# A change to a kernel

A Trainium2 kernel in Tile. Each change is traced through the code before it is run; then its result is given, and at the end why.

## The inputs

From the reference program:

~~~python
D_MODEL = 1024
BATCH = 1
SEQ = 1024
DEPTH = 1
CHUNK = 64
Q_BLOCK = 128
HEAD_DIM = 64
FOX_HEADS = 8
SB_HEADS = 8
FOX_WIDTH = FOX_HEADS * HEAD_DIM
SB_WIDTH = SB_HEADS * HEAD_DIM
MIX_WIDTH = FOX_WIDTH + SB_WIDTH
IN_SPLITS = (FOX_WIDTH, FOX_WIDTH, FOX_WIDTH, FOX_WIDTH, FOX_HEADS,
             SB_WIDTH, SB_WIDTH, SB_WIDTH, SB_WIDTH)
IN_WIDTH = 4 * FOX_WIDTH + FOX_HEADS + 4 * SB_WIDTH
DEEPNORM_ALPHA = (2.0 * DEPTH) ** 0.25
DEEPNORM_BETA = (8.0 * DEPTH) ** -0.25
LN_EPS = 1e-5
kernel_name = "hybrid_fox_stickbreaking_deepnorm_adaln"
_drawn_inputs = setup_inputs
def setup_inputs(seed: int = 0) -> dict:
    key = jax.random.key(seed)
    ks = jax.random.split(key, 16)
    x = jax.random.normal(ks[0], (BATCH, SEQ, D_MODEL), jnp.float32)
    c = jax.random.normal(ks[1], (BATCH, D_MODEL), jnp.float32)
    w_ada = jax.random.normal(ks[2], (DEPTH, D_MODEL, 3 * D_MODEL), jnp.float32) * (0.5 * D_MODEL ** -0.5)
    b_ada = 0.02 * jax.random.normal(ks[3], (DEPTH, 3 * D_MODEL), jnp.float32)
    col_scale = []
    for idx, w in enumerate(IN_SPLITS):
        is_value = idx in (2, 6)
        col_scale.append(jnp.full((w,), DEEPNORM_BETA if is_value else 1.0, jnp.float32))
    col_scale = jnp.concatenate(col_scale)
    w_in = jax.random.normal(ks[4], (DEPTH, D_MODEL, IN_WIDTH), jnp.float32) * (D_MODEL ** -0.5) * col_scale
    b_f = 2.0 + 0.5 * jax.random.normal(ks[5], (DEPTH, FOX_HEADS), jnp.float32)
    w_out = jax.random.normal(ks[6], (DEPTH, MIX_WIDTH, D_MODEL), jnp.float32) * (MIX_WIDTH ** -0.5) * DEEPNORM_BETA
    ln_g = 1.0 + 0.02 * jax.random.normal(ks[7], (DEPTH, D_MODEL), jnp.float32)
    ln_b = 0.02 * jax.random.normal(ks[8], (DEPTH, D_MODEL), jnp.float32)
    return {"x": x, "c": c, "w_ada": w_ada, "b_ada": b_ada, "w_in": w_in, "b_f": b_f,
            "w_out": w_out, "ln_g": ln_g, "ln_b": ln_b}
def setup_inputs(seed=0):
    import zlib
    import numpy as np
    out = dict(_drawn_inputs(seed))
    spreads = {}
    factors = {'b_ada': 8.0, 'b_f': 64.0, 'ln_g': 8.19, 'ln_b': 8.56}
    for name, (base, spread) in spreads.items():
        noise = np.random.default_rng([zlib.crc32(name.encode()), seed]).standard_normal(out[name].shape)
        drawn = base * np.exp(spread * noise) if base else spread * noise
        out[name] = __import__('jax').numpy.asarray(drawn.astype(out[name].dtype))
    for name, factor in factors.items():
        out[name] = (out[name] * factor).astype(out[name].dtype)
    return out
~~~

## The kernel

This version passes the check below.

~~~python
from contextlib import ExitStack
import concourse.bass as bass
import concourse.tile as tile
from concourse import mybir
from concourse.masks import make_identity
from concourse._compat import with_exitstack
F32 = mybir.dt.float32
F32R = mybir.dt.float32r
AF = mybir.ActivationFunctionType
ALU = mybir.AluOpType
P = 128
SEQ = 1024
D = 1024
NB = 8
NPAIR = 8
HD = 64
EPS = 1e-5
ALPHA = 2.0 ** 0.25
SCALE = HD ** -0.5
MASKED = -1.0e30
BIG = 3.0e38
@with_exitstack
def tile_hybrid_layer(
    ctx: ExitStack,
    tc: tile.TileContext,
    x: bass.AP,
    c_t: bass.AP,
    b_ss: bass.AP,
    b_gate: bass.AP,
    w_ss: bass.AP,
    w_gate: bass.AP,
    w_qkg: bass.AP,
    w_vf: bass.AP,
    w_v: bass.AP,
    b_f: bass.AP,
    w_out: bass.AP,
    ln_g: bass.AP,
    ln_b: bass.AP,
    out: bass.AP,
):
    nc = tc.nc
    cp = ctx.enter_context(tc.tile_pool(name="const", bufs=1))
    sb = ctx.enter_context(tc.tile_pool(name="sb", bufs=1))
    ps = ctx.enter_context(tc.tile_pool(name="ps", bufs=1, space=bass.MemoryType.PSUM))
    dr = ctx.enter_context(tc.tile_pool(name="dr", bufs=1, space=bass.MemoryType.DRAM))
    def big(tag, bufs, name, dt=F32, shape=None):
        return sb.tile(shape or [P, 1024], dt, tag=tag, bufs=bufs, name=name)
    def att_tile(name, dt=F32):
        return big("att", 6, name, dt)
    def pt_tile(which, name, dt=F32R, shape=None):
        return big("pth" if which == 0 else "ptl", 3, name, dt, shape)
    def acc_tile(name):
        return ps.tile([P, 512], F32, tag="acc", bufs=2, name=name)
    def pv_tile(name, other=False):
        return ps.tile([P, 512], F32, tag="fl" if other else "pv", bufs=1, name=name)
    def t_tile(name):
        return ps.tile([P, 512], F32, tag="T", bufs=2, name=name)
    def s_tile(name):
        return ps.tile([P, 2, 512], F32, tag="S", bufs=1, name=name)
    RING = 5
    WARM = (1, 1, 0, 0, 0)
    NORM_ON = {6: nc.vector, 7: nc.vector}
    FROW = 12
    SPACE = 5
    GATE = 3
    CASTS_FIRST = (2, 7)
    def after(*instructions):
        stack = ExitStack()
        for i in instructions:
            stack.enter_context(tc.issue_after(i.ins))
        return stack
    ident = cp.tile([P, P], F32, tag="ident", name="ident")
    make_identity(nc, ident)
    causal = cp.tile([P, P], F32, tag="causal", name="causal")
    nc.gpsimd.memset(causal, 0.0)
    nc.gpsimd.affine_select(out=causal, in_=causal, pattern=[[-1, P]], base=0,
                            channel_multiplier=1, compare_op=ALU.is_ge, fill=MASKED)
    ones = cp.tile([P, 1], F32, tag="ones", name="ones")
    nc.gpsimd.memset(ones, 1.0)
    half = cp.tile([P, 1], F32R, tag="half", name="half")
    nc.gpsimd.memset(half.bitcast(F32), 0.5)
    qz = [[cp.tile([P, P], F32R, tag=f"qz{h}{b}", name=f"qz{h}{b}") for b in range(2)] for h in range(2)]
    for h in range(2):
        for t in qz[h]:
            nc.gpsimd.memset(t.bitcast(F32), 0.0)
    gate = cp.tile([P, D], F32, tag="gate", name="gate")
    mhalf = cp.tile([P, 1], F32, tag="mhalf", name="mhalf")
    nc.gpsimd.memset(mhalf, -0.5)
    y_dr = dr.tile([NPAIR, P, SEQ], F32, tag="y_dr", name="y_dr")
    wo_dr = dr.tile([2, NPAIR, P, D], F32, tag="wo_dr", name="wo_dr")
    f_dr = dr.tile([8, SEQ], F32, tag="f_dr", name="f_dr")
    def raw_tile(name):
        return sb.tile([P, 528], F32, tag="wraw", bufs=2, name=name)
    def ring_w(key):
        return [sb.tile([P, 528], F32R, tag=tag, bufs=RING, name=f"{tag}_{key}") for tag in ("whi", "wlo")]
    def fetch_w(key, src, n, scale=None, home=None):
        raw = raw_tile(f"raw_{key}")[:, :n]
        nc.sync.dma_start(raw, src)
        if scale is not None:
            nc.gpsimd.tensor_tensor(raw, raw, scale, op=ALU.mult)
        hi, lo = home or ring_w(key)
        nc.gpsimd.tensor_scalar(hi[:, :n], raw, 1.0, 1.0, op0=ALU.mult, op1=ALU.mult)
        nc.gpsimd.tensor_tensor(lo[:, :n], raw, hi.bitcast(F32)[:, :n], op=ALU.subtract)
        return hi, lo
    def fetch_half(p, m, h):
        return fetch_w(f"{p}_{m}_{h}", w_qkg[p, m, h], 512)
    def fetch_m(p, m):
        return [fetch_half(p, m, h) for h in range(2)]
    E = mybir.EngineType
    start_order = tc.manual_schedule(engines={E.PE, E.SP})
    start_order.__enter__()
    c_sb = cp.tile([P, NB], F32, tag="c_sb", name="c_sb")
    nc.scalar.dma_start(c_sb, c_t)
    xt, wss_sb = [], []
    def load_x(t):
        xi = att_tile(f"x_{t}") if t < 6 else pt_tile(0, f"x_{t}", F32)
        nc.sync.dma_start(xi, x[t * P:(t + 1) * P, :])
        xt.append(xi)
    def load_ss(kb):
        t = sb.tile([P, 2, D], F32, tag="v", bufs=3, name=f"wss_{kb}")
        for a in ((0, 1), (1, 2)):
            nc.sync.dma_start(t[:, a[0]:a[1], :], w_ss[kb, :, a[0]:a[1], :])
        wss_sb.append(t)
    bss_sb = cp.tile([P, NB, 2], F32, tag="bss", name="bss_sb")
    cm = cp.tile([P, NB], F32, tag="cm", name="cm")
    sc = cp.tile([P, NB], F32, tag="sc", name="sc")
    nc.scalar.activation(cm, c_sb, AF.Sigmoid)
    nc.gpsimd.tensor_tensor(sc, cm, c_sb, op=ALU.mult)
    sc_all = s_tile("sc_all")
    for kt in range(NB):
        nc.tensor.matmul(sc_all[:, kt // 4, kt % 4 * P:][:, :P], sc[:, kt:kt + 1].to_broadcast([P, P]), ident,
                         start=True, stop=True)
    powed, joined = [None], {}
    def ln_finish(st, name, with_eps=False):
        mv = sb.tile([P, 2], F32, tag="mv", bufs=3, name=f"mv_{name}")
        joined["last"] = nc.vector.bn_aggr(mv, st)
        rs = sb.tile([P, 2], F32, tag="rs", bufs=3, name=f"rs_{name}")
        var = mv[:, 1:2]
        if not with_eps:
            var = rs[:, 0:1]
            nc.gpsimd.tensor_scalar_add(var, mv[:, 1:2], EPS)
        powed[0] = nc.gpsimd.tensor_tensor(rs[:, 0:1], var, mhalf, op=ALU.pow)
        return mv, rs
    def ln_stats(src, name):
        st = sb.tile([P, 3, 6], F32, tag="st", bufs=3, name=f"st_{name}")[:, :2, :]
        nc.vector.bn_stats(st[:, 0, :], src[:, 0:512])
        nc.vector.bn_stats(st[:, 1, :], src[:, 512:1024])
        return ln_finish(st, name)
    u_hi = [big(f"u{kb}", 1, f"uh_{kb}", F32R) for kb in range(NB)]
    u_lo = [big(f"v{kb}", 1, f"ul_{kb}", F32R) for kb in range(NB)]
    modc = cp.tile([P, NB, 2], F32, tag="modc", name="modc")
    norm = {}
    def norm_stats(t):
        mv, rs = norm[t] = ln_stats(xt[t], f"a{t}")
        joined[t] = joined.pop("last")
        if t not in NORM_ON:
            nc.gpsimd.tensor_scalar(rs[:, 1:2], mv[:, 0:1], rs[:, 0:1], -1.0, op0=ALU.mult, op1=ALU.mult)
    def norm_x(t, a=0, b=D):
        mv, rs = norm[t]
        xs = xt[t][:, a:b]
        if t in NORM_ON:
            return NORM_ON[t].tensor_scalar(xs, xs, mv[:, 0:1], rs[:, 0:1], op0=ALU.subtract, op1=ALU.mult)
        return nc.scalar.activation(xs, xs, AF.Identity, scale=rs[:, 0:1], bias=rs[:, 1:2])
    def mod_term(kb, i):
        w = wss_sb[kb][:, i, :].rearrange("p (a b) -> p a b", a=2)
        return nc.vector.tensor_tensor_reduce(out=w, in0=sc_all, in1=w, op0=ALU.mult, op1=ALU.add, scale=1.0,
                                              scalar=bss_sb[:, kb, i:i + 1], accum_out=modc[:, kb, i:i + 1])
    xT = {}
    def u_turn(kb, a=0, b=512, tp=None, tiles=None):
        tp = xT[kb, a] = tp or t_tile(f"xT_{kb}_{a}")
        for t in tiles or range(a // P, b // P):
            nc.tensor.transpose(tp[:, t * P - a:t * P - a + P], xt[t][:, kb * P:(kb + 1) * P], ident)
    def u_high(kb, a=0, b=512):
        return nc.scalar.activation(u_hi[kb][:, a:b], xT[kb, a][:, :b - a], AF.Identity,
                                    scale=modc[:, kb, 0:1], bias=modc[:, kb, 1:2])
    def u_full(kb, a=0, b=512):
        full = xT[kb, a][:, :b - a]
        return nc.scalar.activation(full, full, AF.Identity, scale=modc[:, kb, 0:1], bias=modc[:, kb, 1:2])
    def u_round(kb, a=0, b=512):
        u_high(kb, a, b)
        return u_full(kb, a, b)
    def u_rest(kb, a=0, b=512):
        return nc.vector.tensor_tensor(u_lo[kb][:, a:b], xT.pop((kb, a))[:, :b - a],
                                       u_hi[kb].bitcast(F32)[:, a:b], op=ALU.subtract)
    def evac_q(p, ch, acc, qst, heads):
        s = slice(ch * 512, ch * 512 + 512)
        for h in heads:
            r = slice(h * HD, h * HD + HD)
            o = slice((1 - h) * HD, (1 - h) * HD + HD)
            nc.scalar.activation(qst[h][r, s], acc[r, :], AF.Copy, scale=SCALE)
            nc.vector.scalar_tensor_tensor(qst[h][o, s], acc[r, :], SCALE, qst[h].bitcast(F32)[r, s],
                                           op0=ALU.mult, op1=ALU.subtract)
    def evac_k(p, ch, acc, kst, klo, heads):
        s = slice(ch * 512, ch * 512 + 512)
        for h in heads:
            r = slice(h * HD, h * HD + HD)
            o = slice((1 - h) * HD, (1 - h) * HD + HD)
            first = nc.scalar.copy(kst[h][r, s], acc[r, :])
            kf = kst[h].bitcast(F32)
            nc.sync.dma_start(kf[o, s], kf[r, s])
            if p not in CASTS_FIRST:
                last = nc.vector.tensor_tensor(klo[r, s], acc[r, :], kf[r, s], op=ALU.subtract)
        if p in CASTS_FIRST:
            for h in heads:
                r = slice(h * HD, h * HD + HD)
                last = nc.vector.tensor_tensor(klo[r, s], acc[r, :], kst[h].bitcast(F32)[r, s], op=ALU.subtract)
        return first, last
    def evac_g(p, ch, acc, sg):
        s = slice(ch * 512, ch * 512 + 512)
        nc.scalar.activation(sg[:, s], acc, AF.Tanh, scale=0.5)
        nc.vector.scalar_tensor_tensor(sg[:, s], sg[:, s], 1.0, acc, op0=ALU.add, op1=ALU.mult)
    def m_step(acc, tiles, kt, ch):
        hi, lo = tiles[kt // 4]
        c = slice((kt % 4) * P, (kt % 4) * P + P)
        s = slice(ch * 512, ch * 512 + 512)
        nc.tensor.matmul(acc, hi[:, c], u_hi[kt][:, s], start=(kt == 0), stop=False)
        nc.tensor.matmul(acc, hi[:, c], u_lo[kt][:, s], start=False, stop=False)
        nc.tensor.matmul(acc, lo[:, c], u_hi[kt][:, s], start=False, stop=(kt == NB - 1))
    qst, kst, klo, sgt, vt = {}, {}, {}, {}, {}
    def make_q(p):
        qst[p] = [big("q", 4, f"q_{p}_{h}", F32R) for h in range(2)]
    def make_k(p):
        kst[p] = [big("k", 4, f"k_{p}_{h}", F32R) for h in range(2)]
        klo[p] = big("kl", 2, f"kl_{p}", F32R)
    def make_g(p):
        sgt[p] = big("sg", 2, f"sg_{p}")
    def evac_m(p, m, ch, acc, heads=(0, 1)):
        if m == 0:
            evac_q(p, ch, acc, qst[p], heads)
        elif m == 1:
            return evac_k(p, ch, acc, kst[p], klo[p], heads)
        else:
            evac_g(p, ch, acc, sgt[p])
    def gen_m(p, m):
        tiles = fetch_m(p, m)
        yield
        (make_q, make_k, make_g)[m](p)
        for ch in ((1, 0) if m == 2 and p >= 4 else (0, 1)):
            acc = acc_tile(f"m_{p}_{m}_{ch}")
            for kt in range(NB):
                m_step(acc, tiles, kt, ch)
                if kt == NB - 1:
                    evac_m(p, m, ch, acc)
                if kt % 2 == 1:
                    yield
    fsb = cp.tile([P, 8, NB], F32, tag="fsb", name="fsb")
    flf = cp.tile([P, 1 + 8 * NB], F32, tag="flf", name="flf")
    nc.gpsimd.memset(flf[:, 0:1], 0.0)
    later = cp.tile([P, 8, NB], F32, tag="later", name="later")
    nc.gpsimd.memset(later, 1.0)
    nc.gpsimd.memset(later[:, :, 0:1], 0.0)
    def make_v(g):
        for p in (2 * g, 2 * g + 1):
            vt[p] = sb.tile([P, NB, 256], F32R, tag="v", bufs=3, name=f"v_{p}")
    v_last = []
    def v_tile(g, t, acc, quarters):
        n = 264 if g == 1 else 256
        ts_ = slice(t * P, (t + 1) * P)
        for kt in range(NB):
            hi, lo = quarters[kt // 2]
            s = slice((kt % 2) * n, (kt % 2) * n + n)
            nc.tensor.matmul(acc[:, :n], u_hi[kt][:, ts_], hi[:, s], start=(kt == 0), stop=False)
            nc.tensor.matmul(acc[:, :n], u_lo[kt][:, ts_], hi[:, s], start=False, stop=False)
            nc.tensor.matmul(acc[:, :n], u_hi[kt][:, ts_], lo[:, s], start=False, stop=(kt == NB - 1))
            if kt == 3:
                yield
        for i in range(2):
            v4 = vt[2 * g + i].rearrange("p t (x c) -> p t x c", c=HD)
            a4 = acc[:, i * P:(i + 1) * P].rearrange("p (x c) -> p x c", c=HD)
            v_last[:] = [nc.scalar.copy(v4[:, t, 0::2, :], a4),
                         nc.vector.tensor_tensor(v4[:, t, 1::2, :], a4, v4.bitcast(F32)[:, t, 0::2, :],
                                                 op=ALU.subtract)]
        if g == 1:
            nc.vector.tensor_tensor(fsb[:, :, t], acc[:, 256:264], bf_sb, op=ALU.add)
        yield
    def gen_v(g, quarters=None, tiles=range(NB)):
        n = 264 if g == 1 else 256
        if quarters is None:
            quarters = []
            for h in range(4):
                src = w_vf[h] if g == 1 else w_v[g - (g > 1), h]
                quarters.append(fetch_w(f"v{g}_{h}", src, 2 * n))
        yield
        if g:
            make_v(g)
        for t in tiles:
            yield from v_tile(g, t, acc_tile(f"v_{g}_{t}"), quarters)
    def forget_logs():
        ff = fsb.rearrange("p h t -> p (h t)")
        ab = cp.tile([P, 64], F32, tag="fab", name="fab")
        lf = flf[:, 1:]
        nc.scalar.activation(ab, ff, AF.Abs)
        nc.scalar.activation(ab, ab, AF.Sigmoid)
        nc.scalar.activation(ab, ab, AF.Ln)
        nc.gpsimd.tensor_scalar(ff, ff, 0.0, 1.0, op0=ALU.min, op1=ALU.mult)
        nc.gpsimd.tensor_tensor(lf, ff, ab, op=ALU.add)
        return lf
    def forget_rows(lf):
        scratch = att_tile("fscratch")
        tri, fr = scratch[:, :P], scratch[:64, P:2 * P]
        nc.gpsimd.memset(tri, 1.0)
        nc.gpsimd.affine_select(out=tri, in_=tri, pattern=[[1, P]], base=0,
                                channel_multiplier=-1, compare_op=ALU.is_ge, fill=0.0)
        fp = t_tile("fcum")
        nc.tensor.matmul(fp[:, 64:129], ones.to_broadcast([P, P]), flf, start=True, stop=True)
        nc.tensor.matmul(fp[:, :64], tri, lf, start=True, stop=True)
        pre = fsb.rearrange("p h t -> p (h t)")
        nc.vector.tensor_tensor_scan(pre, fp[:, 64:128], later.rearrange("p h t -> p (h t)"), initial=0.0,
                                     op0=ALU.add, op1=ALU.mult)
        fc = cp.tile([P, 64], F32, tag="fab", name="fc")
        nc.vector.scalar_tensor_tensor(fc, fp[:, :64], -1.0, pre, op0=ALU.mult, op1=ALU.subtract)
        yield
        ft = t_tile("frow")[:64, :P]
        nc.tensor.transpose(ft, fc, ident)
        nc.scalar.copy(fr, ft)
        nc.sync.dma_start(f_dr.rearrange("h (t p) -> (h t) p", p=P), fr)
        yield
    fb = {}
    def load_fb(hh):
        fb[hh] = att_tile(f"fb_{hh}")
        nc.scalar.dma_start(fb[hh], f_dr[hh:hh + 1, :].to_broadcast([P, SEQ]))
    st_w, st_pt = {}, {}
    floor, ps_causal = [], []
    zq = {}
    turn = [0, 0]
    def att_query(u):
        p, h, i = u
        zq[u] = z = qz[h][turn[h] % 2]
        turn[h] += 1
        r = slice(h * HD, h * HD + HD)
        nc.scalar.copy(z[r, :], qst[p][h].bitcast(F32)[r, i * P:i * P + P])
    def att_causal(u):
        p, h, i = u
        if p >= 4:
            f = fb[2 * (p - 4) + h]
            dg = slice(i * P, i * P + P)
            nc.vector.tensor_tensor(f[:, dg], f[:, dg], ps_causal[0][:, :P] if ps_causal else causal, op=ALU.add)
    def att_scores(u, following):
        p, h, i = u
        z = zq.pop(u)
        ke = (i + 1) * P
        ns = 1 if ke <= 512 else 2
        w = ke // ns
        qs = slice(i * P, i * P + P)
        dg = slice(ke - P, ke)
        if p >= 4:
            f = fb[2 * (p - 4) + h]
        S = s_tile(f"S_{p}_{h}_{i}")
        for s in range(ns):
            ks = slice(s * w, s * w + w)
            nc.tensor.matmul(S[:, s, :w], qst[p][h][:, qs], kst[p][h][:, ks], start=True, stop=False)
            nc.tensor.matmul(S[:, s, :w], z, klo[p][:, ks], start=False, stop=True)
        v3 = lambda a: a[:, :ke].rearrange("p (a b) -> p a b", a=ns)
        if p >= 4:
            a = att_tile(f"a_{p}_{h}_{i}")
            nm = sb.tile([P, 1], F32, tag="nm", bufs=4, name=f"nm_{p}_{h}_{i}")
            l = sb.tile([P, 1], F32, tag="l", bufs=4, name=f"l_{p}_{h}_{i}")
            rows = nc.vector.tensor_tensor_reduce(out=v3(a), in0=S[:, :ns, :w], in1=v3(f),
                                           op0=ALU.add, op1=ALU.min, scale=-1.0, scalar=BIG,
                                           accum_out=nm)
            if following:
                with after(rows):
                    att_causal(following)
            nc.scalar.activation(a[:, :ke], a[:, :ke], AF.Exp, scale=-1.0, bias=nm, accum_out=l)
            nc.vector.reciprocal(l, l)
            nc.gpsimd.tensor_scalar(a[:, :ke], a[:, :ke], l, 1.0, op0=ALU.mult, op1=ALU.mult)
            st_w[u] = a
        else:
            kp = att_tile(f"kp_{p}_{h}_{i}")
            be = att_tile(f"be_{p}_{h}_{i}")
            nc.scalar.activation(v3(kp), S[:, :ns, :w], AF.Sigmoid, scale=-1.0)
            nc.scalar.activation(v3(be), S[:, :ns, :w], AF.Sigmoid)
            n = min(ke, 512)
            rv = kp[:, ke - n:ke][:, ::-1]
            scan = nc.vector.tensor_tensor_scan(rv, rv, floor[0][:, 512 - n:][:, ::-1], initial=0.0,
                                                op0=ALU.mult, op1=ALU.max)
            if ke > n:
                rv = kp[:, :ke - n][:, ::-1]
                scan = nc.vector.tensor_tensor_scan(rv, rv, floor[0][:, 0:1].to_broadcast([P, ke - n]),
                                                    initial=kp[:, ke - n:ke - n + 1], op0=ALU.mult, op1=ALU.max)
            with after(scan):
                att_causal(following)
            nc.gpsimd.tensor_tensor(be[:, :ke - 1], be[:, :ke - 1], kp[:, 1:ke], op=ALU.mult)
            nc.gpsimd.memset(be[:, ke - 1:ke], 0.0)
            st_w[u] = be
    def att_transpose(u):
        p, h, i = u
        a = st_w.pop(u)
        j, qo = i // 2, (i % 2) * P
        for g in range((i // 4) + 1):
            n = min(4, i + 1 - 4 * g)
            if (p, h, j, g) not in st_pt:
                st_pt[p, h, j, g] = [pt_tile(x, f"pt{x}_{p}_{h}_{j}_{g}", F32R, [P, 4, 256])
                                     for x in range(2)]
            hi, lo = st_pt[p, h, j, g]
            tp = t_tile(f"T_{p}_{h}_{i}_{g}")
            for b in range(n):
                kb = 4 * g + b
                nc.tensor.transpose(tp[:, b * P:(b + 1) * P], a[:, kb * P:(kb + 1) * P], ident)
            t3 = tp[:, :n * P].rearrange("p (a b) -> p a b", a=n)
            nc.scalar.copy(hi[:, :n, qo:qo + P], t3)
            nc.vector.tensor_tensor(lo[:, :n, qo:qo + P], t3, hi.bitcast(F32)[:, :n, qo:qo + P],
                                    op=ALU.subtract)
    y_last = []
    def att_pv(p, h, j):
        acc = pv_tile(f"pv_{p}_{h}_{j}")
        last = 2 * j + 1
        def product(part, kb, m=P, start=False, stop=False):
            pt = st_pt[p, h, j, kb // 4][part]
            q0 = P if kb == last else 0
            nc.tensor.matmul(acc[:m, q0:256], vt[p][:, kb, h * P:h * P + m], pt[:, kb % 4, q0:],
                             start=start, stop=stop)
        for kb in range(max(1, last - 1)):
            product(0, kb, start=kb == 0)
        product(0, last)
        for kb in range(last - 1):
            product(1, kb, HD)
        product(1, last, HD)
        if j:
            product(1, last - 1, HD)
        product(0 if j else 1, last - 1, stop=True)
        r = slice(h * HD, h * HD + HD)
        o = slice((1 - h) * HD, (1 - h) * HD + HD)
        qs = slice(j * 256, j * 256 + 256)
        ty = sb.tile([P, 512], F32, tag="ty", bufs=2, name=f"ty_{p}_{h}_{j}")
        tm, yt = ty[:, :256], ty[:, 256:]
        nc.scalar.copy(tm[r, :], acc[o, :256])
        nc.vector.tensor_tensor(yt[r, :], acc[r, :256], tm[r, :], op=ALU.add)
        nc.gpsimd.tensor_tensor(yt[r, :], yt[r, :], sgt[p][r, qs], op=ALU.mult)
        if p == NPAIR - 1:
            if not y_last:
                y_last.extend([big("sg", 2, "y7h", F32R), big("kl", 2, "y7l", F32R)])
            yh, yl = y_last
            nc.scalar.copy(yh[r, qs], yt[r, :])
            nc.gpsimd.tensor_tensor(yl[r, qs], yt[r, :], yh.bitcast(F32)[r, qs], op=ALU.subtract)
        else:
            nc.sync.dma_start(y_dr[p, r, qs], yt[r, :])
    def chain(gens):
        for g in gens:
            yield from g
    def beside(main, side):
        for x_ in main:
            next(side, None)
            yield
        for _ in side:
            pass
    START = ((0, 0), (0, 1), (0, 2), (1, 0), (1, 1))
    NW = 4
    xt_early = t_tile("xT_early")
    acc0 = [t_tile("st_q0"), acc_tile("st_k0"), acc_tile("st_g0"), pv_tile("st_q1"), pv_tile("st_k1", True)]
    raw_w, split, split_at, used = {}, {}, {}, [0]
    raws = []
    def start_raw(n):
        if used[0] % 2 == 0:
            raws.append(big("qk"[len(raws) // 4], 4, f"raws_{len(raws)}"))
        a = used[0] % 2 * 512
        used[0] += n
        return raws[-1][:, a:a + n * 512]
    def load_w4(kb, n=1):
        raw = start_raw(n).rearrange("p (m c) -> p m c", m=NW)
        src = w_qkg.rearrange("p m h k c -> (p m) h k c")[0:NW, kb // 4, :, kb % 4 * P:(kb % 4 + n) * P]
        nc.sync.dma_start(raw, src.rearrange("m k c -> k m c"))
        for d in range(n):
            raw_w["k", kb + d] = raw[:, :, d * P:(d + 1) * P]
    def load_w1(h):
        raw = start_raw(1)
        nc.sync.dma_start(raw, w_qkg[START[NW][0], START[NW][1], h])
        raw_w["h", h] = raw.rearrange("p (m c) -> p m c", m=4)
    def start_split(key):
        n = len(split)
        if n < RING:
            hi, lo = ring_w(f"st{n}")
        else:
            home = (pt_tile(1, f"hw_{n}") if n < RING + 3 else pt_tile(0, f"hw_{n}") if n == RING + 3
                    else big("sg", 2, f"hw_{n}", F32R))
            hi, lo = home[:, :512], home[:, 512:]
        split[key] = hi, lo
        h3, l3 = (t[:, :512].rearrange("p (m c) -> p m c", m=4) for t in (hi, lo))
        first = nc.gpsimd.tensor_scalar(h3, raw_w[key], 1.0, 1.0, op0=ALU.mult, op1=ALU.mult) if key == ("k", 0) \
            else nc.scalar.copy(h3, raw_w[key])
        split_at[key] = (first,
                         nc.gpsimd.tensor_tensor(l3, raw_w[key], h3.bitcast(F32), op=ALU.subtract))
    def start_steps(ns, accs, kb, a=0, b=512, parts=(0, 1)):
        s = slice(a, b)
        w = {}
        for n in ns:
            hi, lo = split[("k", kb) if n < NW else ("h", kb // 4)]
            at = n if n < NW else kb % 4
            w[n] = hi[:, at * P:at * P + P], lo[:, at * P:at * P + P]
        if 0 in parts:
            turns = [(n, x) for n in ns for x in range(2)] if kb else [(n, x) for x in range(2) for n in ns]
            for n, x in turns:
                nc.tensor.matmul(accs[n], w[n][x], u_hi[kb][:, s], start=(kb == 0 and x == 0), stop=False)
        if 1 in parts:
            for n in ns:
                nc.tensor.matmul(accs[n], w[n][0], u_lo[kb][:, s], start=False, stop=(kb == NB - 1))
    def busy(n):
        for _ in range(n):
            nc.tensor.matmul(acc0[NW].rearrange("p (a b) -> p a b", a=4), ident,
                             ident.rearrange("p (a b) -> p a b", a=1).to_broadcast([P, 4, P]),
                             start=True, stop=True)
    nc.scalar.dma_start(bss_sb, b_ss)
    for t in range(4):
        load_x(t)
    load_ss(0)
    load_w4(0)
    load_ss(1)
    load_w4(1)
    load_w1(0)
    load_ss(2)
    load_w1(1)
    load_w4(2, 2)
    busy(WARM[0])
    for t in range(4):
        norm_stats(t)
        if t:
            norm_x(t - 1)
        if t == 1:
            nc.gpsimd.tensor_scalar_add(bss_sb[:, :, 0], bss_sb[:, :, 0], 1.0)
    FIRST = 256
    norm_x(3, 0, FIRST)
    for i in range(2):
        mod_term(0, i)
    load_ss(3)
    for t in range(4):
        u_turn(0, tp=xt_early, tiles=(t,))
        busy(WARM[1 + t])
    start_split(("k", 0))
    rounded = u_round(0)
    with after(mod_term(1, 0)):
        rest = u_rest(0)
    with after(rest):
        mod_term(1, 1)
    with after(rounded):
        norm_x(3, FIRST, D)
    start_split(("k", 1))
    load_ss(4)
    load_w4(4, 2)
    for p in range(2):
        make_q(p)
        make_k(p)
    ALL = range(NW + 1)
    v0_w, v0_raw = {}, {}
    spare = big("sg", 2, "v0_w2", F32R)
    v0_home = {2: (spare[:, :512], spare[:, 512:]),
               3: [sb.tile([P, 512], F32R, tag="ty", bufs=2, name=f"v0_w3_{x}") for x in range(2)]}
    def v0_load(n):
        if n == 0:
            home = sb.tile([P, 4, 512], F32R, tag="v", bufs=3, name="v0_home")
            v0_home.update({m: (home[:, 2 * m], home[:, 2 * m + 1]) for m in range(2)})
        v0_raw[n] = start_raw(1)
        nc.sync.dma_start(v0_raw[n], w_v[0, n])
    def v0_split(n):
        hi, lo = v0_w[n] = v0_home[n]
        nc.scalar.copy(hi, v0_raw[n])
        nc.gpsimd.tensor_tensor(lo, v0_raw[n], hi.bitcast(F32), op=ALU.subtract)
    for kb in range(NB):
        last = kb == NB - 1
        if last:
            start_steps(ALL[:2], acc0, kb)
            for n in range(2):
                evac_m(*START[n], 0, acc0[n])
            start_steps(ALL[2:], acc0, kb)
            break
        start_steps(ALL[:4], acc0, kb, parts=(0,))
        u_turn(kb + 1, tp=xt_early if kb else acc0[NW])
        with after(split_at["k", kb + 1][0]):
            high = u_high(kb + 1)
        if kb == 0:
            with after(high):
                start_split(("h", 0))
            high = split_at["h", 0][0]
        with after(high):
            u_full(kb + 1)
        sums = [mod_term(kb + 2, 0)] if kb + 2 < NB else [joined[4]]
        with after(*sums):
            rest = u_rest(kb + 1)
        if kb + 2 < NB:
            with after(rest):
                mod_term(kb + 2, 1)
        if kb == 0:
            start_steps(ALL[:4], acc0, kb, parts=(1,))
        else:
            if kb == 1:
                start_steps(ALL[4:], acc0, 0)
            start_steps(ALL[4:], acc0, kb, parts=(0,))
            start_steps(ALL, acc0, kb, parts=(1,))
        if kb + 2 < NB:
            start_split(("k", kb + 2))
        if kb == 2:
            start_split(("h", 1))
        if kb + 5 < NB:
            load_ss(kb + 5)
            if kb == 0:
                load_w4(6, 2)
        if kb == 2:
            for n in range(2):
                v0_load(n)
            load_x(4)
            for n in range(2, 4):
                v0_load(n)
            for t in range(5, NB):
                load_x(t)
        if kb == 5:
            with after(*split_at["k", NB - 1]):
                for n in range(4):
                    v0_split(n)
            norm_stats(4)
            norm_stats(5)
            norm_x(4)
        if kb == 6:
            with after(rest):
                for t in (6, 7):
                    norm_stats(t)
            make_v(0)
    wg = {}
    def load_gate(kt):
        wg[kt] = att_tile(f"wg_{kt}")
        nc.sync.dma_start(wg[kt], w_gate[kt])
    def gate_term(kt, h):
        s = slice(h * 512, h * 512 + 512)
        if kt == 0:
            nc.gpsimd.tensor_scalar(gate[:, s], wg[kt][:, s], sc[:, 0:1], 1.0, op0=ALU.mult, op1=ALU.mult)
        else:
            nc.gpsimd.tensor_scalar(wg[kt][:, s], wg[kt][:, s], sc[:, kt:kt + 1], 1.0, op0=ALU.mult, op1=ALU.mult)
            nc.gpsimd.tensor_tensor(gate[:, s], gate[:, s], wg[kt][:, s], op=ALU.add)
    def gen_gate():
        parts = [pt_tile(0, f"gate_{x}") for x in range(2)]
        nc.scalar.copy(parts[0], gate)
        nc.gpsimd.tensor_tensor(parts[1], gate, parts[0].bitcast(F32), op=ALU.subtract)
        for _ in range(GATE):
            yield
        for h in range(2):
            s = slice(h * 512, h * 512 + 512)
            gp = t_tile(f"gate_{h}")
            for part in range(2):
                nc.tensor.matmul(gp, half.to_broadcast([P, P]), parts[part][:, s], start=(part == 0), stop=(part == 1))
            nc.vector.scalar_tensor_tensor(gate[:, s], bg[:, s], 0.5, gp, op0=ALU.mult, op1=ALU.add)
            yield
    def late_round(kb):
        u_turn(kb, 512, 1024)
        return u_round(kb, 512, 1024), u_rest(kb, 512, 1024)
    make_g(0)
    late_acc = s_tile("st_late")
    def v_first(t, acc):
        for _ in v_tile(0, t, acc, v0_w):
            pass
    v_first(0, late_acc[:, 0, :])
    with after(*v_last):
        for t in (5, 6, 7):
            norm_x(t)
    v_first(1, t_tile("v_0_1"))
    v_first(2, late_acc[:, 1, :])
    late_round(0)
    rounded = late_round(1)
    v_first(3, acc_tile("v_0_3"))
    acc1 = [late_acc[:, 0, :], late_acc[:, 1, :]]
    evacs = [(2, 0), (3, 0), (3, 1), (4, 0), (4, 1)]
    for kb in range(NB):
        if kb + 2 < NB:
            rounded = late_round(kb + 2)
        start_steps(range(2), acc1, kb, 512, 1024)
        if kb < 4:
            load_gate(kb)
            gate_term(kb, 0)
            gate_term(kb, 1)
        if kb == 3:
            v0_w.update((n, fetch_w(f"v0_{n}b", w_v[0, n], 512)) for n in (2, 3))
            for kt in range(4, NB):
                load_gate(kt)
                gate_term(kt, 0)
                gate_term(kt, 1)
            bg = pt_tile(1, "bg", F32)
            nc.sync.dma_start(bg, b_gate.to_broadcast([P, D]))
        if kb < len(evacs):
            n, h = evacs[kb]
            with after(*rounded):
                evac_m(*START[n], 0, acc0[n], (h,))
    acc1 += [pv_tile("st_g0b", True), pv_tile("st_q1b"), acc_tile("st_k1b")]
    for n in range(5):
        if n >= 2:
            for kb in range(NB):
                start_steps((n,), acc1, kb, 512, 1024)
        last_evac = evac_m(*START[n], 1, acc1[n])
        if n == 2:
            floor.append(ps.tile([P, 512], F32, tag="fl", bufs=1, name="floor"))
            nc.vector.memset(floor[0][:, :512 - P], 0.0)
            nc.scalar.copy(floor[0][:, 512 - P:], ident)
    bf_sb = cp.tile([P, 8], F32, tag="bf", name="bf_sb")
    nc.sync.dma_start(bf_sb, b_f.to_broadcast([P, 8]))
    start_order.__exit__(None, None, None)
    pe_order = tc.manual_schedule(engines={E.PE})
    pe_order.__enter__()
    def gen_forget():
        logs = forget_logs()
        for _ in range(FROW):
            yield
        yield from forget_rows(logs)
    wo = {}
    def load_wo(pr):
        hi = big(f"u{pr}", 1, f"woh_{pr}", F32R)
        lo = big(f"v{pr}", 1, f"wol_{pr}", F32R)
        nc.sync.dma_start(hi.bitcast(F32), wo_dr[0, pr])
        nc.sync.dma_start(lo.bitcast(F32), wo_dr[1, pr])
        wo[pr] = (hi, lo)
    def gen_split_out():
        for pr in range(NPAIR):
            for h in range(2):
                s = slice(h * 512, h * 512 + 512)
                hi, lo = fetch_w(f"o{pr}_{h}", w_out[pr * P:(pr + 1) * P, s], 512, gate[:, s])
                nc.sync.dma_start(wo_dr[0, pr, :, s], hi.bitcast(F32)[:, :512])
                nc.sync.dma_start(wo_dr[1, pr, :, s], lo.bitcast(F32)[:, :512])
                for _ in range(SPACE):
                    yield
    lgb = {}
    def load_ln():
        lgb[0] = sb.tile([P, 2, D], F32, tag="v", bufs=3, name="lngb")
        nc.sync.dma_start(lgb[0][:, 0, :], ln_g.to_broadcast([P, D]))
        nc.sync.dma_start(lgb[0][:, 1, :], ln_b.to_broadcast([P, D]))
    ps_ln = []
    def ln_to_psum():
        both = s_tile("ps_gain")
        ps_ln.append([both[:, c, :] for c in range(2)])
        ps_ln.append([t_tile(f"ps_bias_{c}") for c in range(2)])
        for i in range(2):
            for c in range(2):
                nc.scalar.copy(ps_ln[i][c], lgb[0][:, i, c * 512:c * 512 + 512])
    y_t = {}
    def load_y(t):
        ts_ = slice(t * P, (t + 1) * P)
        for p0, n in ((0, 4), (4, 3)):
            raw = raw_tile(f"yr_{t}_{p0}")[:, :n * P]
            nc.sync.dma_start(raw.rearrange("p (a q) -> p a q", q=P),
                              y_dr[p0:p0 + n, :, ts_].rearrange("a p q -> p a q"))
            hi, lo = y_t[t, p0 // 4] = ring_w(f"y_{t}_{p0}")
            nc.gpsimd.tensor_scalar(hi[:, :n * P], raw, 1.0, 1.0, op0=ALU.mult, op1=ALU.mult)
            nc.gpsimd.tensor_tensor(lo[:, :n * P], raw, hi.bitcast(F32)[:, :n * P], op=ALU.subtract)
    o_acc = {}
    OUT_ORDER = (6, 7, 4, 5, 2, 3, 0, 1)
    def groups(t):
        return ((0, 512), (512, 768), (768, 1024)) if t == OUT_ORDER[-1] else ((0, 512), (512, 1024))
    def o_step(t, h, pr):
        if pr == 0:
            o_acc[t, h] = acc_tile(f"o_{t}_{h}")
        acc = o_acc[t, h]
        if pr == NPAIR - 1:
            yh, yl = (v[:, t * P:(t + 1) * P] for v in y_last)
        else:
            yh, yl = (v[:, pr % 4 * P:][:, :P] for v in y_t[t, pr // 4])
        hi, lo = wo[pr]
        s = slice(*groups(t)[h])
        acc = acc[:, :s.stop - s.start]
        nc.tensor.matmul(acc, yh, hi[:, s], start=(pr == 0), stop=False)
        nc.tensor.matmul(acc, yl, hi[:, s], start=False, stop=False)
        nc.tensor.matmul(acc, yh, lo[:, s], start=False, stop=(pr == NPAIR - 1))
    res = {}
    def o_half(t, h):
        ts_ = slice(t * P, (t + 1) * P)
        s = slice(*groups(t)[h])
        ng = len(groups(t))
        if h == 0:
            xr = big("k", 4, f"xr_{t}")
            nc.sync.dma_start(xr, x[ts_, :])
            res[t] = (att_tile(f"r_{t}"), xr, sb.tile([P, 3, 6], F32, tag="st", bufs=3, name=f"st_b{t}")[:, :ng, :])
        r, xr, st = res[t]
        nc.vector.scalar_tensor_tensor(r[:, s], xr[:, s], ALPHA, o_acc[t, h][:, :s.stop - s.start],
                                       op0=ALU.mult, op1=ALU.add)
        nc.vector.bn_stats(st[:, h, :], r[:, s])
        final = t == OUT_ORDER[-1]
        if final and h == 0:
            nc.gpsimd.tensor_scalar_add(st[:, 0, 2:3], st[:, 0, 2:3], EPS * D)
        if h == ng - 1:
            mv, rs = ln_finish(st, f"b{t}", with_eps=final)
            cuts = ((0, 512), (512, 832)) if t == OUT_ORDER[-1] else ((0, 512), (512, 1024))
            for a, b in cuts:
                gain, bias = ((ps_ln[i][a // 512][:, :b - a] for i in range(2)) if ps_ln else
                              (lgb[0][:, i, a:b] for i in range(2)))
                nc.vector.scalar_tensor_tensor(r[:, a:b], r[:, a:b], mv[:, 0:1], gain,
                                               op0=ALU.subtract, op1=ALU.mult)
                nc.vector.scalar_tensor_tensor(r[:, a:b], r[:, a:b], rs[:, 0:1], bias,
                                               op0=ALU.mult, op1=ALU.add)
                nc.sync.dma_start(out[ts_, a:b], r[:, a:b])
            if t == OUT_ORDER[-1]:
                e = slice(832, 1024)
                nc.gpsimd.tensor_scalar(rs[:, 1:2], mv[:, 0:1], rs[:, 0:1], -1.0, op0=ALU.mult, op1=ALU.mult)
                nc.scalar.activation(r[:, e], r[:, e], AF.Identity, scale=rs[:, 0:1], bias=rs[:, 1:2])
                nc.gpsimd.tensor_tensor(r[:, e], r[:, e], lgb[0][:, 0, e], op=ALU.mult)
                nc.vector.tensor_tensor(r[:, e], r[:, e], ps_ln[1][1][:, 832 - 512:], op=ALU.add)
                nc.sync.dma_start(out[ts_, e], r[:, e])
    def gen_out_first(t):
        for h in range(2):
            for pr in range(NPAIR - 1):
                o_step(t, h, pr)
                yield
    def gen_out_last(t):
        for h in range(2):
            o_step(t, h, NPAIR - 1)
            o_half(t, h)
            yield
    def gen_out(t):
        for h in range(len(groups(t))):
            for pr in range(NPAIR):
                o_step(t, h, pr)
                if pr == NPAIR - 1:
                    o_half(t, h)
                yield
    def gen_last_g(p):
        tiles = fetch_m(p, 2)
        yield
        make_g(p)
        accs = [acc_tile(f"m_{p}_2_{ch}") for ch in range(2)]
        for kt in range(NB):
            for ch in (1, 0):
                m_step(accs[ch], tiles, kt, ch)
            if kt == NB - 1:
                for ch in (1, 0):
                    evac_m(p, 2, ch, accs[ch])
            load_wo(kt)
            yield
    fillers = chain([
        beside(chain([gen_v(0, v0_w, range(4, NB)), gen_m(1, 2)]), gen_gate()),
        gen_m(2, 0), gen_m(2, 1), gen_v(1),
        beside(chain([gen_m(2, 2), gen_m(3, 0), gen_m(3, 1), gen_m(3, 2)]), gen_forget()),
        gen_m(4, 0), gen_m(4, 1), gen_v(2),
        beside(chain([gen_m(4, 2), gen_m(5, 0), gen_m(5, 1), gen_m(5, 2),
                      gen_m(6, 0), gen_m(6, 1), gen_v(3), gen_m(6, 2),
                      gen_m(7, 0), gen_m(7, 1)]), gen_split_out()),
        gen_last_g(7),
    ])
    FILL = (18, 36, 34, 34, 36, 36, 29, 8)
    LEAD = 2
    LAG = 2
    W0 = 100.0
    OUT0 = 4
    TAIL = (2, 2, 2, 2, 2, 2, 4, 4, 4, 4, 8)
    G7 = 6
    YLOAD = (6, 9, 12, 14, 16)
    done = [0]
    def fill(want):
        while done[0] < want:
            done[0] += 1
            next(fillers, None)
    def order(p):
        if p < 4:
            return [(p, h, i) for h in range(2) for i in range(NB)]
        if p < NPAIR - 1:
            return [(p, h, i) for h in range(2) for i in reversed(range(NB))]
        return [(p, h, i + d) for i in reversed(range(0, NB, 2)) for h in range(2) for d in (1, 0)]
    units = [u for p in range(NPAIR) for u in order(p)]
    want = [0.0]
    for p in range(NPAIR):
        size = [W0 + u[2] + 1 for u in order(p)]
        if p == NPAIR - 1:
            size = [1] * G7 + [0] * (16 - G7)
        for w in size:
            for _ in range(2):
                want.append(want[-1] + FILL[p] * w / (2 * sum(size)))
    want += [want[-1]] * 16
    seen = set()
    ready = []
    LAST = 16 * (NPAIR - 1)
    tail = chain([gen_out_first(6), gen_out_last(6)] + [gen_out(t) for t in OUT_ORDER[1:]])
    for k in range(len(units) + LAG + 1):
        if k < len(units):
            if k == 16 * 4 - 1:
                load_fb(0)
                load_fb(1)
            if k == 0:
                att_query(units[0])
            with after(*last_evac if k == 0 else ()):
                att_scores(units[k], units[k + 1] if k + 1 < len(units) else None)
            if k == 16 * 4 - 1:
                ps_causal.append(ps.tile([P, 512], F32, tag="fl", bufs=1, name="ps_causal"))
                nc.scalar.copy(ps_causal[0][:, :P], causal)
            if k + 1 < len(units):
                att_query(units[k + 1])
            p, h, i = units[k]
            if 4 <= p < NPAIR - 1 and i == 0:
                load_fb(2 * (p - 4) + h + 2)
        fill(want[2 * k + LEAD + 1])
        while ready:
            att_pv(*ready.pop(0))
        if LAG <= k < len(units) + LAG:
            u = units[k - LAG]
            att_transpose(u)
            seen.add(u)
            if (u[0], u[1], u[2] ^ 1) in seen:
                ready.append((u[0], u[1], u[2] // 2))
        fill(want[2 * k + LEAD + 2])
        if k >= LAST + OUT0:
            for _ in range(TAIL[min(k - LAST - OUT0, len(TAIL) - 1)]):
                next(tail, None)
        if k == LAST:
            load_y(6)
            load_ln()
        for i, d in enumerate(YLOAD):
            if k == LAST + d:
                load_y(OUT_ORDER[i + 1])
    for t in OUT_ORDER[1 + len(YLOAD):]:
        load_y(t)
    ln_to_psum()
    for _ in tail:
        pass
    pe_order.__exit__(None, None, None)
_OUTS = [((1024, 1024), 'float32')]
def _layout(i):
    import numpy as np
    w_ada, b_ada, w_in, w_out = (np.asarray(i[k])[0] for k in ('w_ada', 'b_ada', 'w_in', 'w_out'))
    a = {}
    a['x'] = np.asarray(i['x'])[0]
    a['c_t'] = np.asarray(i['c']).reshape(8, 128).T
    a['b_ss'] = np.stack([b_ada[1024:2048].reshape(8, 128), b_ada[:1024].reshape(8, 128)], 2).transpose(1, 0, 2)
    a['b_gate'] = b_ada[None, 2048:]
    ss = np.stack([w_ada[:, 1024:2048], w_ada[:, :1024]], 0).reshape(2, 1024, 8, 128)
    a['w_ss'] = ss.transpose(2, 3, 0, 1)
    a['w_gate'] = w_ada[:, 2048:].reshape(8, 128, 1024)
    base = {'q': (2056, 0), 'k': (2568, 512), 'v': (3080, 1024), 'g': (3592, 1536)}
    def cols(n, p):
        o = base[n][p // 4] + (p % 4) * 128
        return w_in[:, o:o + 128]
    m = np.stack([np.stack([cols(n, p) for n in 'qkg'], 0) for p in range(8)], 0)
    a['w_qkg'] = m.reshape(8, 3, 2, 4, 128, 128).transpose(0, 1, 2, 4, 3, 5).reshape(8, 3, 2, 128, 512)
    def quarter(w):
        n = w.shape[1]
        return w.reshape(4, 2, 128, n).transpose(0, 2, 1, 3).reshape(4, 128, 2 * n)
    v = [np.concatenate([cols('v', 2 * g), cols('v', 2 * g + 1)], 1) for g in range(4)]
    a['w_vf'] = quarter(np.concatenate([v[1], w_in[:, 2048:2056]], 1))
    a['w_v'] = np.stack([quarter(v[g]) for g in (0, 2, 3)], 0)
    a['b_f'] = np.asarray(i['b_f'])
    a['w_out'] = np.concatenate([w_out[512:], w_out[:512]], 0)
    a['ln_g'] = np.asarray(i['ln_g'])
    a['ln_b'] = np.asarray(i['ln_b'])
    return a
def kernel(**inputs):
    import numpy as _np
    import concourse.bacc as _bacc
    import concourse.tile as _tile
    from concourse import mybir as _mybir
    from concourse.bass_utils import run_bass_kernel_spmd as _run
    nc = _bacc.Bacc("TRN2", target_bir_lowering=False, num_devices=1, dynamic_dma_scratch_size=2048)
    arrays, args = {}, []
    for name, v in _layout(inputs).items():
        a = _np.ascontiguousarray(v)
        arrays[f"in_{name}_dram"] = a
        args.append(nc.dram_tensor(f"in_{name}_dram", a.shape, _mybir.dt.from_np(a.dtype), kind="ExternalInput").ap())
    for i, (shape, dtype) in enumerate(_OUTS):
        dt = _mybir.dt.from_np(_np.dtype(dtype))
        args.append(nc.dram_tensor(f"out_{i}_dram", shape, dt, kind="ExternalOutput").ap())
    with _tile.TileContext(nc, schedule_with_timeline_sim=True) as tc:
        tile_hybrid_layer(tc, *args)
    r = _run(nc, [arrays], core_ids=[0])
    return r.results[0]["out_0_dram"].reshape(1, 1024, 1024)
~~~

## The check

Each version is built for the chip and then run in the instruction-level simulator with its race detector on. The run must end, and the outputs must be finite and agree with the reference within bounds. A version can fail by a data race, a semaphore race, a deadlock, NaN or inf, wrong values, a read of memory that it has not written, or a refusal by the build. The simulator fills memory that was never written with NaN and refuses most reads of bytes that still belong to an earlier tile. Tile gives a tile its slot at its first write; tiles of one tag take their slots in the order in which the code first writes them, while other ready work may be reordered; a deadlock over slots is found when the kernel is built.

## Change 1, to the kernel above

~~~diff
--- before.py
+++ after.py
@@ -166,10 +166,19 @@
         return nc.vector.tensor_tensor_reduce(out=w, in0=sc_all, in1=w, op0=ALU.mult, op1=ALU.add, scale=1.0,
                                               scalar=bss_sb[:, kb, i:i + 1], accum_out=modc[:, kb, i:i + 1])
     xT = {}
+    raw_x = {}
+    turner = qz[1][1]
+    def copy_x(t):
+        raw_x[t] = att_tile(f"xc_{t}", F32R)
+        nc.sync.dma_start(raw_x[t].bitcast(F32), xt[t])
     def u_turn(kb, a=0, b=512, tp=None, tiles=None):
         tp = xT[kb, a] = tp or t_tile(f"xT_{kb}_{a}")
         for t in tiles or range(a // P, b // P):
-            nc.tensor.transpose(tp[:, t * P - a:t * P - a + P], xt[t][:, kb * P:(kb + 1) * P], ident)
+            to, cols = tp[:, t * P - a:t * P - a + P], slice(kb * P, (kb + 1) * P)
+            if t in raw_x:
+                nc.tensor.transpose(to.bitcast(F32R), raw_x[t][:, cols], turner)
+            else:
+                nc.tensor.transpose(to, xt[t][:, cols], ident)
     def u_high(kb, a=0, b=512):
         return nc.scalar.activation(u_hi[kb][:, a:b], xT[kb, a][:, :b - a], AF.Identity,
                                     scale=modc[:, kb, 0:1], bias=modc[:, kb, 1:2])
@@ -645,10 +654,14 @@
     def v_first(t, acc):
         for _ in v_tile(0, t, acc, v0_w):
             pass
+    copy_x(4)
+    nc.scalar.copy(turner, ident)
     v_first(0, late_acc[:, 0, :])
     with after(*v_last):
         for t in (5, 6, 7):
             norm_x(t)
+            if t == 5:
+                copy_x(t)
     v_first(1, t_tile("v_0_1"))
     v_first(2, late_acc[:, 1, :])
     late_round(0)
@@ -676,6 +689,7 @@
             n, h = evacs[kb]
             with after(*rounded):
                 evac_m(*START[n], 0, acc0[n], (h,))
+    nc.gpsimd.memset(turner.bitcast(F32), 0.0)
     acc1 += [pv_tile("st_g0b", True), pv_tile("st_q1b"), acc_tile("st_k1b")]
     for n in range(5):
         if n >= 2:
~~~

### Trace

1. The diff, hunk by hunk.
   - Hunk 1 adds the dict `raw_x`, the alias `turner = qz[1][1]` (const pool, [128,128] F32R), and `copy_x`, which takes one slot of tag `att` and issues one SP DMA. In `u_turn`, row tiles found in `raw_x` are transposed as F32R against `turner`, and others as before.
   - Hunk 2 adds `copy_x(4)`, `nc.scalar.copy(turner, ident)`, and `copy_x(5)` behind `norm_x(5)`.
   - Hunk 3 adds a GpSimd memset of `turner` to zero after the late loop.

2. Which calls take the new branch? `u_turn` in the start phase uses a=0, b=512, so t is 0 to 3, and `raw_x` is still empty there. `late_round(kb)` uses 512 to 1024, so t is 4 to 7: tiles 4 and 5 take the F32R branch, 6 and 7 the old one. For t=4, `t * P - a` is 0; for t=5 it is 128. The columns in `tp` are unchanged. `late_round(0)` is written after both `copy_x` calls, so no late turn misses the dict.

3. Does the copy hold the normalised x? For t=4, `norm_x(4)` was written in the kb==5 trip of the start loop, over all 1024 columns (a=0, b=D), on ScalarE and in place. The DMA in `copy_x(4)` reads `xt[4]` afterwards, a read-after-write that Tile turns into a semaphore wait. For t=5, `copy_x(t)` stands directly after `norm_x(t)` in the loop body, so the same holds. Tiles 6 and 7 are on VectorE through `NORM_ON` and are read from `xt` as before.

4. Slots of `att` (6 bufs). x_0 to x_5 fill all six. xc_4 is the seventh first write and needs x_0 gone: its last reader is `u_turn(7)` in the kb==6 trip, written earlier on PE. xc_5 then takes x_1's place with the same last reader.
   - wg_0 and wg_1 follow into the places of x_2 and x_3, also free after `u_turn(7)`.
   - wg_2 and wg_3 need x_4 and x_5. Their last reader is now the copy DMA, already ahead on SP, so these free early.
   - wg_4 and wg_5, written at kb==3, need xc_4 and xc_5, which are last read by `late_round(7)` in the kb=5 trip. wg_6 and wg_7 need wg_0 and wg_1, freed by GpSimd `gate_term`.

5. Does SP, held in code order by `manual_schedule`, form a cycle at wg_4? SP would wait at `load_gate(4)` for PE to reach the kb=7 late transposes. PE before those runs `start_steps(range(2), acc1, kb, 512, 1024)` for kb 0 to 4 and the `late_round` turns. These need `split` weights loaded long ago, `u_hi`/`u_lo` from ScalarE and VectorE, and two T slots emptied by the same engines. None needs an SP transfer written after `load_gate(4)`. The k evacuations, `evac_m(*START[n], 0, acc0[n], (h,))` for n=4, do issue SP copies after it, but PE does not read those keys until the attention. Without the change, x_4's last reader was that same transpose, so a wait of wg_4 on x_4 would have had the same shape. No cycle appears.

6. Does `copy_x(5)` inside `with after(*v_last)` get an ordering edge that hurts? The edges go to instructions on the engines of `v_last`, ScalarE and VectorE. The copy is on SP. It waits for `norm_x(5)`, which waits for the V evacuation of tile 0; that depends on `v0_w` loaded earlier on SP. Nothing circular there.

7. The borrowed `turner`. It is zeroed at setup, then overwritten in full by `nc.scalar.copy(turner, ident)`, a ScalarE write of F32R; 0 and 1 survive any rounding. Could a late transpose see zeros? The copy is written before every late turn, and the PE read waits for it. The closing memset is written after the loop whose kb=5 trip traces `late_round(7)`, the last turn, so it must wait for those PE reads.

8. Is `qz[1][1]` right for attention again? `att_query` for h=1 writes only rows 64 to 127 of `z`, and scores need rows 0 to 63 zero. The first use of `qz[1][1]` is the second h=1 unit, traced after the memset, and the memset covers all 128 rows. `t.bitcast(F32)` is the form used at setup. GpSimd touches SBUF only here, so no PSUM rule is met.

9. Operand legality of `nc.tensor.transpose(to.bitcast(F32R), raw_x[t][:, cols], turner)`. Input and identity are both F32R in SBUF, and the output is a PSUM view of the same dtype, as the Trainium skill's PSUM page asks: transposes write the input dtype uncast. `bitcast` on a slice already occurs in `h3.bitcast(F32)`. The elements are 4 bytes, so that page's paired-slot hazard for 1- and 2-byte transposes does not apply. The one bank of `tp` receives four transposes, none accumulating; a `first_mm` clearing bits leaves finished data alone.

10. Could the builder refuse an F32R operand whose bytes came through `raw_x[t].bitcast(F32)`? `load_wo` fills `hi.bitcast(F32)` by DMA and PE then reads `hi` as F32R. In that case the bytes were rounded beforehand; here they are not. A check that looks at the kind of producer sees the same form, a DMA, in both.

11. Does the F32R transpose keep all the bits of x? The DMA has F32 on both sides, so nothing is cast. The PE then moves data in transpose mode, described as uncast output. Were it to round like an F32R product, u for tokens 512 to 767 would lose the low part that `u_rest` computes, and the result would be off by about the F32R step. The Trainium skill does not state F32R transpose width separately. "Uncast" points to a bit move, but this stays the open risk.

12. Weighing. Slots, order, restoration of zeros and shapes all close. The riskiest new access is the PE read of unrounded bytes as F32R. The line that bears on it is the transpose into `to.bitcast(F32R)`, the input dtype: transpose mode is described as uncast output. The forecast is a pass; failing that, wrong values from rounding come first, then a refusal by the build.

Verdict before the run: it passes the check (chance of passing: 70 in 100).

### Result

The version passed the check.

## Why change 1 passed

A near version deadlocked:

~~~text
DeadlockException: Deadlock detected!
Tile ident_r_581 (needed by I-582, InstTensorCopy from kernel.py::663) is waiting for a slot of tag 'ptl' of pool 'sb' (bufs=3); all of that tag's slots are held by hw_5_343, hw_6_346, hw_7_391.
Tile S_0_0_0_959 (needed by I-960, InstMatmult from kernel.py::359) is waiting for a slot of tag 'S' of pool 'ps' (bufs=1); all of that tag's slots are held by st_late_541.
Tile raw_1_2_0_1238 (needed by I-1239, InstDMACopy from kernel.py::98) is waiting for a slot of tag 'wraw' of pool 'sb' (bufs=2); all of that tag's slots are held by raw_v0_2b_769, raw_v0_3b_775.
[cut]
~~~

From that version to this one:

~~~diff
--- before.py
+++ after.py
@@ -168,4 +168,5 @@
     xT = {}
     raw_x = {}
+    turner = qz[1][1]
     def copy_x(t):
         raw_x[t] = att_tile(f"xc_{t}", F32R)
@@ -174,9 +175,9 @@
         tp = xT[kb, a] = tp or t_tile(f"xT_{kb}_{a}")
         for t in tiles or range(a // P, b // P):
-            o = tp[:, t * P - a:t * P - a + P]
+            to, cols = tp[:, t * P - a:t * P - a + P], slice(kb * P, (kb + 1) * P)
             if t in raw_x:
-                nc.tensor.transpose(o.bitcast(F32R), raw_x[t][:, kb * P:(kb + 1) * P], ident_r)
+                nc.tensor.transpose(to.bitcast(F32R), raw_x[t][:, cols], turner)
             else:
-                nc.tensor.transpose(o, xt[t][:, kb * P:(kb + 1) * P], ident)
+                nc.tensor.transpose(to, xt[t][:, cols], ident)
     def u_high(kb, a=0, b=512):
         return nc.scalar.activation(u_hi[kb][:, a:b], xT[kb, a][:, :b - a], AF.Identity,
@@ -654,12 +655,12 @@
         for _ in v_tile(0, t, acc, v0_w):
             pass
+    copy_x(4)
+    nc.scalar.copy(turner, ident)
     v_first(0, late_acc[:, 0, :])
-    copy_x(4)
     with after(*v_last):
         for t in (5, 6, 7):
             norm_x(t)
-            copy_x(t)
-    ident_r = pt_tile(1, "ident_r", F32R, [P, 1024])[:, :P]
-    nc.scalar.copy(ident_r, ident)
+            if t == 5:
+                copy_x(t)
     v_first(1, t_tile("v_0_1"))
     v_first(2, late_acc[:, 1, :])
@@ -689,4 +690,5 @@
             with after(*rounded):
                 evac_m(*START[n], 0, acc0[n], (h,))
+    nc.gpsimd.memset(turner.bitcast(F32), 0.0)
     acc1 += [pv_tile("st_g0b", True), pv_tile("st_q1b"), acc_tile("st_k1b")]
     for n in range(5):
~~~

The place most likely to break was the memory for the F32R identity, because every late transpose of tiles 4 and 5 waits for it. `turner = qz[1][1]` borrows a const-pool tile already written at setup, so it needs no new slot.

The near version wrote `ident_r = pt_tile(1, "ident_r", F32R, [P, 1024])[:, :P]`, tag `ptl`, bufs=3. Its message says the slots are held by hw_5, hw_6 and hw_7. Counting `start_split` calls, those are ("k", 4), ("h", 1) and ("k", 5). Their last readers are the late `start_steps(..., acc1, kb, 512, 1024)`, down to the n=2 to 4 passes after the loop. PE keeps code order, and `late_round(0)` stands before all of them, needing `ident_r`. That closes the cycle. The waits for S (held by st_late) and wraw (held by raw_v0_2b, raw_v0_3b) are likely downstream. `bg` uses the same tag safely: only the gate work reads it, after these products.

Borrowing is sound because `nc.scalar.copy(turner, ident)` precedes the late turns, and `nc.gpsimd.memset(turner.bitcast(F32), 0.0)` follows the last one and precedes `att_query`, which rewrites only rows 64 to 127 of that tile. The slot rule comes from the message and the stated check.

The trace in hindsight. The forecast was right. Steps 7 and 8 decided it, with step 1's note that `turner` is a const-pool tile: late readers, memset and first attention use recount correctly. The trace never asked what a fresh slot for the identity would have cost, which is the near version's fault.



Step 4's "wg_4 and wg_5, written at kb==3, need xc_4 and xc_5", and step 5's reliance on it, rest on a guess at fixed rotation; the message speaks of all slots of a tag being held, so an earlier-freed wg slot could serve.

The result settles the doubts of steps 10 and 11 for the builder and simulator; the F32R transpose width on the chip is not run.

To carry over. When a new operand is needed early on an engine held in code order, count its tag's slots and find the last readers of the holders: if those stand later on that engine, the build deadlocks. When an existing tile is borrowed instead, check that its old contents are restored between the last borrowed read and the next use.
